# A change to a kernel

A Trainium2 kernel in raw Bass. Each change is traced through the code before it is run; then its result is given, and at the end why.

## The inputs

From the reference program:

~~~python
D_MODEL = 1024
BATCH = 1
SEQ = 256
DEPTH = 1
DA_HEADS = 4
DA_HEAD_DIM = 64
DA_WIDTH = DA_HEADS * 2 * DA_HEAD_DIM
SB_HEADS = 8
SB_HEAD_DIM = 64
SB_WIDTH = SB_HEADS * SB_HEAD_DIM
ROPE_THETA = 10000.0
Q_BLOCK = 128
IN_SIZES = (DA_WIDTH, DA_WIDTH, DA_WIDTH, SB_WIDTH, SB_WIDTH, SB_WIDTH, D_MODEL, D_MODEL)
IN_WIDTH = 3 * DA_WIDTH + 3 * SB_WIDTH + 2 * D_MODEL
N_EXPERTS = 32
TOP_K = 4
D_FF = D_MODEL
SWIGLU_LIMIT = 7.0
SWIGLU_ALPHA = 1.702
MOE_BLOCK = 256
NORM_EPS = 1e-5
kernel_name = "hybrid_diffattn_stickbreak_moe"
_drawn_inputs = setup_inputs
def setup_inputs(seed: int = 0) -> dict:
    key = jax.random.key(seed)
    ks = jax.random.split(key, 24)
    f32 = jnp.float32
    L, D, E, F = DEPTH, D_MODEL, N_EXPERTS, D_FF
    def nrm(k, shape, scale):
        return jax.random.normal(k, shape, f32) * scale
    return {
        "x": nrm(ks[0], (BATCH, SEQ, D), 1.0),
        "norm_mix_g": 1.0 + nrm(ks[1], (L, D), 0.01),
        "w_in": nrm(ks[2], (L, D, IN_WIDTH), D ** -0.5),
        "lambda_q1": nrm(ks[3], (L, DA_HEAD_DIM), 0.1),
        "lambda_k1": nrm(ks[4], (L, DA_HEAD_DIM), 0.1),
        "lambda_q2": nrm(ks[5], (L, DA_HEAD_DIM), 0.1),
        "lambda_k2": nrm(ks[6], (L, DA_HEAD_DIM), 0.1),
        "da_subln_g": 1.0 + nrm(ks[7], (L, 2 * DA_HEAD_DIM), 0.01),
        "w_da_out": nrm(ks[8], (L, DA_WIDTH, D), DA_WIDTH ** -0.5),
        "w_sb_out": nrm(ks[9], (L, SB_WIDTH, D), SB_WIDTH ** -0.5),
        "w_o": nrm(ks[10], (L, D, D), D ** -0.5),
        "norm_ffn_g": 1.0 + nrm(ks[11], (L, D), 0.01),
        "w_router": nrm(ks[12], (L, D, E), D ** -0.5),
        "b_router": nrm(ks[13], (L, E), 0.01),
        "w_gate": nrm(ks[14], (L, E, D, F), D ** -0.5),
        "b_gate": nrm(ks[15], (L, E, F), 0.01),
        "w_up": nrm(ks[16], (L, E, D, F), D ** -0.5),
        "b_up": nrm(ks[17], (L, E, F), 0.01),
        "w_down": nrm(ks[18], (L, E, F, D), F ** -0.5),
        "b_down": nrm(ks[19], (L, E, D), 0.01),
        "norm_final_g": 1.0 + nrm(ks[20], (D,), 0.01),
    }
def setup_inputs(seed=0):
    import zlib
    import numpy as np
    out = dict(_drawn_inputs(seed))
    spreads = {}
    factors = {'lambda_q2': 25.781,
     'da_subln_g': 3.667,
     'b_gate': 21.592,
     'b_up': 31.649,
     'b_down': 51.857,
     'norm_final_g': 200.0,
     'norm_ffn_g': 3.603,
     'b_router': 2.703}
    for name, (base, spread) in spreads.items():
        noise = np.random.default_rng([zlib.crc32(name.encode()), seed]).standard_normal(out[name].shape)
        drawn = base * np.exp(spread * noise) if base else spread * noise
        out[name] = __import__('jax').numpy.asarray(drawn.astype(out[name].dtype))
    for name, factor in factors.items():
        out[name] = (out[name] * factor).astype(out[name].dtype)
    return out
~~~

## The kernel

This version passes the check below. Parts that the changes do not touch are left out, as marked.

~~~python
from contextlib import ExitStack
import numpy as np
import concourse.bass as bass
import concourse.mybir as mybir
from concourse.alu_op_type import AluOpType as ALU
F32 = mybir.dt.float32
BF16 = mybir.dt.bfloat16
I32 = mybir.dt.int32
ACT = mybir.ActivationFunctionType
AX = mybir.AxisListType
P = 128
T = 256
NT = T // P
D = 1024
KC = D // P
# ... lines 16 to 18 left out
W512 = 512
E = 32
FF = 1024
TOP_K = 4
SLOTS = T // 4
ROUNDS = T // SLOTS
PAIRS = E // 2
PAIRS_PER_ITER = 2
ITERS = PAIRS // PAIRS_PER_ITER
SLOTS_AT_ALL = 12
SLOT_COLS = 4096
HEAD_LOADS = 14
LOADS_PER_PAIR = 12
# ... lines 32 to 36 left out
FIRST_COLS = T + W512
# ... lines 38 to 53 left out
def constants():
# ... lines 55 to 64 left out
    c[:, C_IOTA:C_IOTA + SLOTS] = 1.0 + np.arange(SLOTS)[None, :]
# ... lines 66 to 70 left out
    def __init__(self, engine, semaphore, base=0):
        self.engine, self.semaphore, self.base, self.n = engine, semaphore, base, 0
# ... lines 73 to 79 left out
HEAD_SLOT = {1: 1, 2: 2, 3: 3, 4: 4, 5: 5, 6: 6, 7: 7, 8: 1, 9: 2, 10: 3, 11: 5, 12: 4, 13: 6}
# ... lines 81 to 87 left out
STEP_COLS = {QA: 0, KA: 512, VA: 1024, QB: 1536, KB: 2048, VB: 2560, GA0: 3072, GA1: 3584, GB0: 4096, GB1: 4608}
DVE_STEPS_PER_ITER = 6
SC_PER_PAIR = 4
SC_AHEAD = SC_PER_PAIR - 1
SLOT_OF = [7, 1, 8, 0, 2, 9, 3, 5, 10, 4, 6, 11]
assert sorted(SLOT_OF) == list(range(SLOTS_AT_ALL))
# ... lines 94 to 99 stand in the diff
    with ctx:
        def sb(name, cols, dt=F32):
            return ctx.enter_context(nc.sbuf_tensor(name, [P, cols], dt))
        def sem(name):
            return ctx.enter_context(nc.semaphore(name))
        ring = sb("ring", SLOTS_AT_ALL * SLOT_COLS)
        def whole(s):
            at = SLOT_OF.index(s)
            return ring[:, at * SLOT_COLS:(at + 1) * SLOT_COLS]
        def unit(m):
            return ring[:, 2 * m * SLOT_COLS:2 * (m + 1) * SLOT_COLS]
        def slot(s, rows, cols):
            return whole(s).rearrange("p (c n) -> p c n", c=rows)
        x_t = sb("x", NT * D)
        xT_r = sb("xT", D)
        g_r = sb("g", D)
        r_va = sb("region_va", D)
        def carve(region, start, cols):
            return region[:, start:start + cols]
        r_kv = carve(whole(8), 0, 2048)
        cst2 = carve(whole(8), 2048, C_KEEP - C_SEED)
        lam_in = carve(whole(8), 2048 + C_KEEP - C_SEED, 256)
        rope_t = carve(whole(8), 2304 + C_KEEP - C_SEED, 2 * T)
        r_w = carve(whole(9), 0, 4 * (BLOCKS + SEG))
        r_wt = carve(whole(9), 4 * (BLOCKS + SEG), 768)
        r_qa = carve(whole(10), 0, 2048)
        r_ka = carve(whole(10), 2048, 1024)
        r_o = carve(whole(10), 3072, 1024)
        r_a1 = carve(whole(11), 0, 2048)
        r_a2 = carve(whole(11), 2048, 2048)
        r_ob = xT_r[:, :]
        r_tb = g_r[:, :]
        ident = sb("ident", P)[:, :]
        iota = sb("iota", SLOTS)[:, :]
# ... lines 134 to 136 left out
        g_ffn = sb("g_ffn", KC)
        g_sub = sb("g_sub", 1)
        br = sb("br", E)
        bias3 = sb("bias3", 2 * D, BF16)[:, :].rearrange("p (w n) -> p w n", w=2)
# ... lines 141 to 143 left out
        first = ring[:, SLOT_OF.index(10) * SLOT_COLS:SLOT_OF.index(10) * SLOT_COLS + KC + KC * FIRST_COLS]
# ... lines 145 to 164 left out
        g_s = o_s = g_r[:, :]
# ... lines 166 to 169 left out
        xT = xT_r[:, :].rearrange("p (c s) -> p c s", c=KC)
# ... lines 171 to 206 left out
        hTm = r_va[:, :].rearrange("p (c s) -> p c s", c=KC)
# ... lines 208 to 238 left out
        sel_r, gs_r, gT_r = sb("sel", NT * P), sb("gs", NT * P), sb("g_T", NT * P)
        s_sel = sel_r[:, :].rearrange("p (a s) -> p a s", a=NT)
        gs = gs_r[:, :].rearrange("p (a s) -> p a s", a=NT)
        g_T = gT_r[:, :]
        wr3 = gT_r[:, :].rearrange("p (c e) -> p c e", c=KC)
# ... lines 244 to 257 left out
        def bank(b, n=1):
            return ps[:, b * W512:(b + n) * W512]
        def seven_bank(k, g):
            return bank(seven_banks(k)[g])[:, 0:T].rearrange("p (f t) -> p f t", f=2)
        def pair_bank(q):
            return 2 * (q % 2)
        Y_B = 4
        slot_loaded = [sem(f"slot_loaded{s}") for s in range(SLOTS_AT_ALL)]
        unit_loaded = [sem(f"unit_loaded{m}") for m in range(UNITS)]
        third_even = sem("third_even")
# ... lines 268 to 277 stand in the diff
        ld_bd4, ld_gfin, ld_bias, ld_bias3 = sem("ld_bd4"), sem("ld_gfin"), sem("ld_bias"), sem("ld_bias3")
        stored = sem("stored")
        const_cast, zeroed = sem("const_cast"), sem("zeroed")
        dve_own, act_own = sem("dve_own"), sem("act_own")
        rstd_ready = sem("rstd_ready")
        squared, summed, sum_spread, rooted, hg_ready, h_ready = (sem(n) for n in (
# ... lines 284 to 301 left out
        rk_first, sel_first, gat_mid, xT_mid = sem("rk_first"), sem("sel_first"), sem("gat_mid"), sem("xT_mid")
# ... lines 303 to 306 left out
        sel_ready, oh_ready, gat_done, xT_ready, gat_first, xT_first = (sem(n) for n in (
            "sel_ready", "oh_ready", "gat_done", "xT_ready", "gat_first", "xT_first"))
        up_half = sem("up_half")
        g_clipped, gs_ready, gt_done, gt_ready, sig_ready, act_ready = (sem(n) for n in (
            "g_clipped", "gs_ready", "gt_done", "gt_ready", "sig_ready", "act_ready"))
        ht_done, hT_ready, down_done, o_ready, sc_done, y_added = (sem(n) for n in (
            "ht_done", "hT_ready", "down_done", "o_ready", "sc_done", "y_added"))
# ... lines 314 to 317 left out
        def rounds_after_first(engine, body, before=None, resume=None):
            engine.wait_ge(nr_ready, 1)
            rounds = engine.value_load(nr_i[0:1, 0:1], min_val=1, max_val=ROUNDS)
            with engine.If(rounds > 1):
                if resume:
                    resume()
                with engine.Fori(1, rounds) as r:
                    if before:
                        before(r)
                    with engine.Fori(0, ITERS) as i:
                        body(i, r * ITERS + i)
# ... lines 329 to 331 left out
        def _(sp_):
            def load_first():
                for c in range(KC):
                    lo = KC + c * FIRST_COLS if c else 0
                    hi = KC + (c + 1) * FIRST_COLS
                    sp_.dma_start(first[:, lo:hi], first_d[:, lo:hi]).then_inc(ld_first[c], 16)
            def small_loads():
                sp_.dma_start(cst2, const_d[:, C_SEED:C_KEEP]).then_inc(ld_const, 16)
                sp_.dma_start(rope_t, const_d[:, C_ROPE:C_ROPE + 2 * T]).then_inc(ld_const, 16)
                sp_.dma_start(iota, const_d[:, C_IOTA:C_IOTA + SLOTS]).then_inc(ld_const, 16)
# ... lines 342 to 348 left out
            def later_loads():
                sp_.dma_start(br[:, :], b_router[0].partition_broadcast(P)).then_inc(ld_router, 16)
                sp_.dma_start(wr3, w_router.rearrange("(c p) e -> p c e", c=KC)).then_inc(ld_router, 16)
# ... lines 352 to 357 left out
            for n in HEAD_ORDER:
# ... lines 359 to 361 left out
                    for a in range(NT):
                        sp_.dma_start(x3[:, a, :], x_d[a * P:(a + 1) * P, :]).then_inc(ld_x[a], 16)
                if n == 4:
                    sp_.wait_ge(step_done, QB + 1)
                if n == 8:
                    later_loads()
# ... lines 368 to 378 stand in the diff
            def load_unit(row, m):
                sp_.dma_start(unit(m), experts_v[bass.ds(row, 1)].rearrange("k p n -> (k p) n")
                              ).then_inc(unit_loaded[m], 16)
            def load_last(row):
                p = LOADS_PER_PAIR - 1
                for c, loaded in enumerate((last_rows, unit_loaded[UNITS - 1])):
                    cols = slice(c * (SLOT_COLS // 2), (c + 1) * (SLOT_COLS // 2))
                    from_cols = slice((2 + c) * (SLOT_COLS // 2), (3 + c) * (SLOT_COLS // 2))
                    sp_.dma_start(whole(SLOT_OF[p])[:, cols], experts_v[row][:, from_cols]).then_inc(loaded, 16)
            def load_iteration(i, it, opening=False, closing=False):
                for q in range(PAIRS_PER_ITER):
                    if i is None and q == 0:
                        continue
# ... lines 392 to 398 stand in the diff
                        if n == PAIRS_PER_ITER and m == 0:
                            for p, loaded in enumerate((third_even, unit_loaded[0])):
                                sp_.wait_ge(load_used, n * LOADS_PER_PAIR + p + 1)
                                load_columns(row, p, 0, SLOT_COLS, loaded)
                            continue
                        for p in (2 * m, 2 * m + 1):
                            if i is None and p < HALVED:
                                sp_.wait_ge(first_rows_used, p + 2 if p else 1)
# ... lines 407 to 423 stand in the diff
            slot_free = {7: (step_done, GA1 + 1), 1: (step_done, GB0 + 1), 8: (da_read, HEADS), 0: (step_done, GB1 + 1),
                         2: (step_done, GB1 + 1), 9: (tro, 1), 3: (yb_done, 7), 5: (ya_done, 7),
                         10: (mix_ready, 4), 6: (wo_done, 5), 11: (wo_done, 8)}
# ... lines 427 to 444 stand in the diff
            load_iteration(1, 1, opening=True)
            with sp_.Fori(2, ITERS - 1) as i:
                load_iteration(i, i)
            load_iteration(ITERS - 1, ITERS - 1, closing=True)
            rounds = rounds_after_first(sp_, load_iteration)
            sp_.wait_ge(ht_done, rounds * (2 * PAIRS))
            sp_.dma_start(gfin, norm_final_g.partition_broadcast(P)).then_inc(ld_gfin, 16)
            for a in range(NT):
                for half in range(2):
                    cols = slice(half * W512, (half + 1) * W512)
# ... lines 455 to 458 left out
        def _(pool):
# ... lines 460 to 478 left out
            for half in range(2):
                cols = slice(half * W512, (half + 1) * W512)
# ... lines 481 to 483 left out
        def _(act):
            own = Steps(act, act_own)
            act.dma_start(ident, const_d[:, C_ID:C_ID + P]).then_inc(ld_id, 16)
# ... lines 487 to 496 left out
            nc.scalar.activation(roots, bank(0)[:, 0:T], ACT.Sqrt, scale=1.0 / D, bias=eps).then_inc(rooted, 1)
# ... lines 498 to 625 left out
            nc.scalar.activation(std[:, 1:2], ssq[:, 1:2], ACT.Sqrt, scale=1.0 / D, bias=root_bias).then_inc(std2_ready, 1)
# ... lines 627 to 631 left out
            def expert_iteration(i, it):
                for q in range(PAIRS_PER_ITER):
                    n = it * PAIRS_PER_ITER + q
                    first, second = pair_bank(q), pair_bank(q + 1)
                    act.wait_ge(g_clipped, n + 1)
                    nc.scalar.activation(sg_s, g_s, ACT.Sigmoid, scale=ALPHA).then_inc(sig_ready, 1)
                    act.wait_ge(gt_done, n + 1)
                    nc.scalar.copy(g_T, bank(first)[:, 0:T]).then_inc(gt_ready, 1)
                    for b in range(2):
                        act.wait_ge(ht_done, n * 2 + b + 1)
                        nc.scalar.copy(hTm[:, 4 * b:4 * b + 4, :],
                                       bank(second + b).rearrange("p (c s) -> p c s", c=4)).then_inc(hT_ready, 1)
                    for b in range(2):
                        if b == 0:
                            act.wait_ge(down_done, n + 1)
                        else:
                            act.wait_ge(load_used, it * LOADS_PER_ITER + LOADS_PER_PAIR * (q + 2))
                        nc.scalar.copy(o_s[:, b * W512:(b + 1) * W512], bank(first + b)).then_inc(o_ready, 1)
# ... lines 650 to 670 left out
        def _(dve):
# ... lines 672 to 688 left out
            dve.wait_ge(hg_ready, KC)
# ... lines 690 to 722 left out
            def block_sums(k):
                i = SEVEN[k]
                (b11, b12), (b21, b22) = blocks_of(i)
                dve.wait_ge(slot_loaded[HEAD_SLOT[i]], 16 * head_turn(i))
# ... lines 727 to 866 left out
            dve.wait_ge(slot_loaded[HEAD_SLOT[10]], 16 * 2)
# ... lines 868 to 919 left out
            dve.wait_ge(slot_loaded[HEAD_SLOT[11]], 16 * 2)
            nc.vector.tensor_tensor(d12, d12, d11, ALU.subtract).then_inc(half_sums, 1)
            for half in range(2):
                dve.wait_ge(slot_loaded[HEAD_SLOT[12 + half]], 16 * 2)
# ... lines 924 to 948 left out
            def gate_stick(tokens, features):
                own.settle()
                to = corner(sgb, tokens, features)
                return nc.vector.tensor_tensor(to, corner(mixT, tokens, features), to, ALU.mult)
            def mix(tokens, features):
                to = corner(mixT, tokens, features)
# ... lines 955 to 957 left out
                nc.vector.tensor_tensor(to, to, corner(sgb, tokens, features), ALU.add).then_inc(mix_ready, 1)
# ... lines 959 to 1057 left out
            def one_hot(q, pair):
# ... lines 1059 to 1061 left out
                last.then_inc(oh_ready, 1)
# ... lines 1063 to 1135 left out
            last.then_inc(sel_ready, 1)
            rank(1, bank(4)[:, E:2 * E])
            def select(pair):
                for a in range(NT):
                    last = select_tokens(pair, a)
                last.then_inc(sel_ready, 1)
            def gathered(n_value, banks):
                for b in range(2):
                    dve.wait_ge(gat_done, n_value * 2 - 1 + b)
                    nc.vector.tensor_tensor(xT[:, 4 * b:4 * b + 4, :],
                                            bank(banks + b).rearrange("p (c s) -> p c s", c=4),
                                            g_ffn[:, 4 * b:4 * b + 4].unsqueeze(2).to_broadcast([P, 4, P]),
                                            ALU.mult).then_inc(xT_ready, 1)
# ... lines 1149 to 1184 left out
            def expert_iteration(i, it, closing=False):
                steps = Steps(dve, dve_own, it * DVE_STEPS_PER_ITER + base)
                for q in range(PAIRS_PER_ITER):
                    n = it * PAIRS_PER_ITER + q
                    pair = i * PAIRS_PER_ITER + q
                    first, second = pair_bank(q), pair_bank(q + 1)
                    dve.wait_ge(load_used, it * LOADS_PER_ITER + LOADS_PER_PAIR * (q + 1) + 4)
                    nc.vector.tensor_scalar(g_s, bank(first, 2), LIMIT, None, ALU.min).then_inc(g_clipped, 1)
                    for k in range(2):
                        for a in range(NT):
                            last = nc.vector.tensor_scalar(gs[:, a, k * SLOTS:(k + 1) * SLOTS], iota,
                                                           rkx[:, a, bass.ds(pair * 2 + k, 1)],
                                                           gx[:, a, bass.ds(pair * 2 + k, 1)], ALU.is_equal, ALU.mult)
                    last.then_inc(gs_ready, 1)
                    select(pair + 1)
                    one_hot((q + 1) % 2, pair + 1)
                    dve.wait_ge(sig_ready, n + 1)
                    steps.step(nc.vector.tensor_tensor(g_s, g_s, sg_s, ALU.mult))
                    steps.settle()
                    for half in range(2):
                        cols = slice(half * W512, (half + 1) * W512)
                        if half == 0:
                            dve.wait_ge(up_half, n + 1)
                        else:
                            dve.wait_ge(load_used, it * LOADS_PER_ITER + LOADS_PER_PAIR * (q + 1) + 8)
                        steps.step(nc.vector.tensor_scalar(u_s[:, cols], bank(second + half), LIMIT, -LIMIT, ALU.min,
                                                           ALU.max))
                        steps.settle()
                        nc.vector.scalar_tensor_tensor(out=g_s[:, cols], in0=u_s[:, cols], scalar=1.0, in1=g_s[:, cols],
                                                       op0=ALU.add, op1=ALU.mult).then_inc(act_ready, 1)
                    if not (closing and q == PAIRS_PER_ITER - 1):
                        gathered(n + 2, first)
                assert steps.n == DVE_STEPS_PER_ITER
            dve.wait_ge(sc_done, SC_AHEAD)
# ... lines 1219 to 1221 left out
            def next_round(r):
                nc.vector.tensor_scalar(rkx, rkx, -float(SLOTS), None, ALU.add).then_inc(rank_moved, 1)
# ... lines 1224 to 1227 left out
            def add_experts(a):
                for half in range(2):
                    cols = slice(half * W512, (half + 1) * W512)
                    dve.wait_ge(sc_done, rounds * (SC_PER_PAIR * PAIRS) + 2 * a + half)
# ... lines 1232 to 1253 left out
        def _(pe):
            mm = nc.tensor.matmul
            def wait_slot(n):
                pe.wait_ge(slot_loaded[HEAD_SLOT[n]], 16 * head_turn(n))
# ... lines 1258 to 1308 left out
            def spread_sum():
                pe.wait_ge(zeroed, 1)
                pe.wait_ge(summed, 1)
                mm(bank(0)[:, 0:T], ones, sums[0], start=True, stop=True).then_inc(sum_spread, 1)
# ... lines 1313 to 1321 left out
            def stick_scores(g):
                for hh in (0, 2):
# ... lines 1324 to 1326 left out
                    for c, rows, z in pair:
                        mm(z[:, T:BLOCKS], qbT[rows, c, P:T], kbT[rows, c, P:T], start=True, stop=True).then_inc(sb_z, 1)
# ... lines 1329 to 1395 left out
            def head_values(hd):
# ... lines 1397 to 1402 left out
                mm(o[:, P:T], w[:, T:BLOCKS], v[:, 1], start=True, stop=True).then_inc(da_o, 1)
# ... lines 1404 to 1516 left out
            def first_ranks(c):
                if c == 0:
                    pe.wait_ge(mask_ready, 1)
                    mm(bank(5)[:, 0:E], su_b[:, :], mask_b[:, 0, :], start=True, stop=True).then_inc(rk_first, 1)
# ... lines 1521 to 1529 left out
            def gather_first_tokens(part):
                b, chunks = GATHER_PARTS[part]
                for k, c in enumerate(chunks):
                    mm(bank(b)[:, k * P:(k + 1) * P], x3[:, 0, c * P:(c + 1) * P], s_sel[:, 0, :],
                       start=k == 0, stop=False, skip_group_check=True)
            def gather_second_tokens(part, done):
                b, chunks = GATHER_PARTS[part]
                for k, c in enumerate(chunks):
                    last = mm(bank(b)[:, k * P:(k + 1) * P], x3[:, 1, c * P:(c + 1) * P],
                              s_sel[:, 1, :], start=False, stop=True, skip_group_check=True)
                last.then_inc(done, 1)
            def first_bias(half):
                mm(bank(pair_bank(0) + half), oh[0][0:3 * E, :], bias3[0:3 * E, 0, half * W512:(half + 1) * W512],
                   start=True, stop=False, skip_group_check=True)
# ... lines 1544 to 1547 left out
            pe.wait_ge(oh_ready, 1)
            first_bias(1)
            pe.wait_ge(sel_first, 1)
            for part in range(3):
                gather_first_tokens(part)
            r = bank(4)
            pe.wait_ge(mask_ready, 2)
            mm(r[:, E:2 * E], one_b[:, :], mask_b[:, 0, :], start=True, stop=False).then_inc(load_used, LOADS_PER_PAIR)
            mm(r[:, E:2 * E], su_b[:, :], mask_b[:, 1, :], start=False, stop=True)
            mm(r[:, 2 * E:3 * E], one_b[:, :], mask_b[:, 0, :], start=True, stop=False)
            mm(r[:, 2 * E:3 * E], one_b[:, :], mask_b[:, 1, :], start=False, stop=True).then_inc(rk_done, 1)
            def gather(banks, chunks):
                for c in chunks:
                    for a in range(NT):
                        last = mm(bank(banks + c // 4)[:, (c % 4) * P:(c % 4 + 1) * P], x3[:, a, c * P:(c + 1) * P],
                                  s_sel[:, a, :], start=a == 0, stop=a == NT - 1)
                    if c % 4 == 3:
                        last.then_inc(gat_done, 1)
                return last
            def biases(n, which, banks):
                for half in range(2):
                    mm(bank(banks + half), oh[n % 2][0:3 * E, :], bias3[0:3 * E, which, half * W512:(half + 1) * W512],
                       start=True, stop=False, skip_group_check=True)
            first_bias(0)
            gather_first_tokens(3)
            pe.wait_ge(sel_ready, 1)
            for part in range(2):
                gather_second_tokens(part, gat_first)
            gather_second_tokens(2, gat_done)
            def spread_gates():
                pe.wait_ge(g4_ready, 1)
                nc.tensor.transpose(bank(5)[:, 0:P], gs_r[:, 0:P], ident).then_inc(g4_done, 1)
            def start_y():
                pe.wait_ge(gates_T_ready, 1)
                pe.wait_ge(ld_bd4, 16)
                for r in range(4):
# ... lines 1584 to 1718 stand in the diff
            rounds_after_first(pe, expert_iteration, resume=gather_again)
def rotary_columns():
    return np.arange(W512).reshape(2, 4, 2, HD // 2).transpose(0, 2, 1, 3).reshape(W512)
_PLAIN = ["lambda_q1", "lambda_k1", "lambda_q2", "lambda_k2", "da_subln_g"]
def by_partition(w, cols):
    return np.ascontiguousarray(w[:, cols].reshape(-1, P, cols.stop - cols.start).transpose(1, 0, 2)).reshape(P, -1)
def head_weights(a):
    out = np.empty((HEAD_LOADS, P, SLOT_COLS), np.float32)
    for n, step in enumerate(STEP_OF_SLOT):
        c0 = STEP_COLS[step]
        if step in (QA, KA):
            out[n] = by_partition(a["w_in"][:, c0 + rotary_columns()], slice(0, W512))
        elif step != QB:
            out[n] = by_partition(a["w_in"], slice(c0, c0 + W512))
    out[10] = by_partition(a["w_sb_out"], slice(0, D))
    out[11] = by_partition(a["w_da_out"], slice(0, D))
    for half in range(2):
        out[12 + half] = by_partition(a["w_o"], slice(half * W512, (half + 1) * W512))
    return out[1:].reshape((HEAD_LOADS - 1) * P, SLOT_COLS)
def first_operands(a):
    x_cols = by_partition(a["x"].reshape(T, D)[::-1].T, slice(0, T)).reshape(P, KC, T)
    w_cols = by_partition(a["w_in"], slice(STEP_COLS[QB], STEP_COLS[QB] + W512)).reshape(P, KC, W512)
    gains = a["norm_mix_g"].reshape(KC, P).T
    return np.concatenate([gains, np.concatenate([x_cols, w_cols], 2).reshape(P, KC * FIRST_COLS)], 1)
def expert_weights(a):
    out = np.empty((PAIRS, 3, 2, P, 4, 2, D), np.float32)
    for w, name in enumerate(("w_gate", "w_up", "w_down")):
        out[:, w] = a[name].reshape(PAIRS, 2, 2, 4, P, D).transpose(0, 2, 4, 3, 1, 5)
    return out.reshape(PAIRS * UNITS * P, 2 * SLOT_COLS)
def kernel(**inputs):
# ... lines 1749 to 1758 left out
    give("x", a["x"].reshape(T, D)[::-1])
# ... lines 1760 to 1777 left out
~~~

## The check

Each version is built for the chip and then run in the instruction-level simulator with its race detector on. The run must end, and the outputs must be finite and agree with the reference within bounds. A version can fail by a data race, a semaphore race, a deadlock, NaN or inf, wrong values, a read of memory that it has not written, or a refusal by the build. The simulator fills memory that was never written with NaN and refuses most reads of bytes that still belong to an earlier tile.

## Change 1, to the kernel above

~~~diff
--- before.py
+++ after.py
@@ -94,6 +94,9 @@
 UNITS = LOADS_PER_PAIR // 2
 START_FILL = 8
 HALVED = 5
+SECOND_PAIR_LOADS = [5, 4, 3, 2, 2, 2]
+def unit_count(n, m):
+    return (n - 1 + SECOND_PAIR_LOADS[m]) * 16
 def build(nc, x_d, first_d, lam_q1, lam_k1, lam_q2, lam_k2, subln_g, norm_ffn_g, w_router, b_router, b_gate, b_up,
           b_down4, norm_final_g, head_d, experts_d, const_d, out_d):
     ctx = ExitStack()
@@ -268,10 +271,9 @@
         ld_first, last_rows = [sem(f"ld_first{c}") for c in range(KC)], sem("last_rows")
         load_used = sem("load_used")
         early_rows, first_rows_used = sem("early_rows"), sem("first_rows_used")
-        early_lower, early_columns = sem("early_lower"), sem("early_columns")
+        early_lower = sem("early_lower")
         w_sums, m_sums, out_read = sem("w_sums"), sem("m_sums"), sem("out_read")
         half_sums, out_copied, blocks_used = sem("half_sums"), sem("out_copied"), sem("blocks_used")
-        early_half = [sem(f"early_half{p}") for p in range(HALVED)]
         ld_x = [sem(f"ld_x{a}") for a in range(NT)]
         ld_id, ld_const, ld_const2 = sem("ld_id"), sem("ld_const"), sem("ld_const2")
         ld_vectors, ld_router = sem("ld_vectors"), sem("ld_router")
@@ -368,11 +370,11 @@
                 if n in HEAD_BEFORE:
                     sp_.wait_ge(step_done, HEAD_BEFORE[n] + 1)
                 sp_.dma_start(whole(HEAD_SLOT[n]), head_v[n - 1]).then_inc(slot_loaded[HEAD_SLOT[n]], 16)
-            def load_half(row, p):
+            def load_half(row, p, first_pair=False):
                 m, odd = divmod(p, 2)
                 cols = slice(odd * SLOT_COLS, (odd + 1) * SLOT_COLS)
                 sp_.dma_start(whole(SLOT_OF[p]), experts_v[row][:, cols]
-                              ).then_inc(unit_loaded[m] if odd else slot_loaded[SLOT_OF[p]], 16)
+                              ).then_inc(unit_loaded[m] if odd and not first_pair else slot_loaded[SLOT_OF[p]], 16)
             def load_columns(row, p, lo, hi, loaded):
                 at = (p % 2) * SLOT_COLS
                 sp_.dma_start(whole(SLOT_OF[p])[:, lo:hi], experts_v[row][:, at + lo:at + hi]).then_inc(loaded, 16)
@@ -392,7 +394,7 @@
                     n = it * PAIRS_PER_ITER + q
                     for m in range(UNITS):
                         row = ((0 if i is None else i) * PAIRS_PER_ITER + q) * UNITS + m
-                        if not (closing or i is None or (opening and n == PAIRS_PER_ITER and m == 0)):
+                        if not (closing and q or i is None or (opening and n == PAIRS_PER_ITER and m == 0)):
                             sp_.wait_ge(load_used, n * LOADS_PER_PAIR + 2 * m + 2)
                             load_unit(row, m)
                             continue
@@ -407,17 +409,18 @@
                                 if p == 0:
                                     to, from_ = (r[:, 0:2 * D].rearrange("p (k n) -> p k n", k=2)
                                                  for r in (whole(SLOT_OF[p]), experts_v[row]))
-                                    sp_.dma_start(to[:, :, 0:W512], from_[:, :, 0:W512]).then_inc(early_columns, 16)
+                                    sp_.dma_start(to[:, :, 0:W512], from_[:, :, 0:W512]).then_inc(unit_loaded[m], 16)
                                     sp_.wait_ge(first_rows_used, 2)
-                                    sp_.dma_start(to[:, :, W512:D], from_[:, :, W512:D]).then_inc(early_half[p], 16)
+                                    sp_.dma_start(to[:, :, W512:D], from_[:, :, W512:D]).then_inc(unit_loaded[m], 16)
                                 else:
-                                    load_columns(row, p, 0, SLOT_COLS // 2, early_half[p])
+                                    load_columns(row, p, 0, SLOT_COLS // 2, unit_loaded[m])
                                 sp_.wait_ge(load_used, n * LOADS_PER_PAIR + p + 1)
-                                load_columns(row, p, SLOT_COLS // 2, SLOT_COLS,
-                                             unit_loaded[m] if p % 2 else slot_loaded[SLOT_OF[p]])
+                                load_columns(row, p, SLOT_COLS // 2, SLOT_COLS, unit_loaded[m])
                                 continue
                             sp_.wait_ge(load_used, n * LOADS_PER_PAIR + p + 1)
-                            if n == PAIRS - 1 and p == LOADS_PER_PAIR - 1:
+                            if i is None:
+                                load_columns(row, p, 0, SLOT_COLS, unit_loaded[m])
+                            elif p == LOADS_PER_PAIR - 1:
                                 load_last(row)
                             else:
                                 load_half(row, p)
@@ -427,18 +430,17 @@
             lower, upper = SLOT_OF.index(HEAD_SLOT[12]), SLOT_OF.index(HEAD_SLOT[13])
             for p in range(lower):
                 sp_.wait_ge(*slot_free[SLOT_OF[p]])
-                load_half(p // 2, p)
+                load_half(p // 2, p, first_pair=True)
             sp_.wait_ge(mix_ready, 4)
             load_columns(UNITS - 1, LOADS_PER_PAIR - 1, SLOT_COLS // 2, SLOT_COLS, early_rows)
             sp_.wait_ge(*slot_free[HEAD_SLOT[13]])
-            load_half(upper // 2, upper)
+            load_half(upper // 2, upper, first_pair=True)
             sp_.wait_ge(wo_done, 6)
             load_columns(lower // 2, lower, 0, SLOT_COLS // 2, early_lower)
             sp_.wait_ge(wo_done, 8)
-            load_columns(lower // 2, lower, SLOT_COLS // 2, SLOT_COLS,
-                         unit_loaded[lower // 2] if lower % 2 else slot_loaded[HEAD_SLOT[12]])
+            load_columns(lower // 2, lower, SLOT_COLS // 2, SLOT_COLS, slot_loaded[HEAD_SLOT[12]])
             sp_.wait_ge(*slot_free[SLOT_OF[LOADS_PER_PAIR - 1]])
-            load_columns(UNITS - 1, LOADS_PER_PAIR - 1, 0, SLOT_COLS // 2, unit_loaded[UNITS - 1])
+            load_columns(UNITS - 1, LOADS_PER_PAIR - 1, 0, SLOT_COLS // 2, slot_loaded[SLOT_OF[LOADS_PER_PAIR - 1]])
             sp_.wait_ge(rt_done, 2)
             sp_.dma_start(bd4, b_down4).then_inc(ld_bd4, 16)
             load_iteration(None, 0)
@@ -1584,135 +1586,135 @@
                     rows = slice(r * E, (r + 1) * E)
                     last = mm(bank(Y_B + r), gates_T[rows, :], bd4[rows, :], start=True, stop=True)
                 last.then_inc(sc_done, SC_AHEAD)
-            def expert_iteration(i, it, opening=False, closing=False):
-                for q in range(PAIRS_PER_ITER):
-                    n = it * PAIRS_PER_ITER + q
-                    first_pair, last_pair = opening and q == 0, closing and q == PAIRS_PER_ITER - 1
-                    first, second = pair_bank(q), pair_bank(q + 1)
-                    def loaded(m):
-                        s = SLOT_OF[m]
-                        if opening and q == 1 and m < HALVED:
-                            pe.wait_ge(early_half[m], 16)
-                            if m == 0:
-                                pe.wait_ge(early_columns, 16)
-                        if first_pair and m == LOADS_PER_PAIR - 1:
-                            pe.wait_ge(early_rows, 16)
-                        if first_pair and s == HEAD_SLOT[12]:
-                            pe.wait_ge(early_lower, 16)
-                        if m % 2 == 0 and (opening or closing):
-                            before = list(HEAD_SLOT.values()).count(s)
-                            pe.wait_ge(slot_loaded[s], (before + (1 if opening else 3) + q) * 16)
-                        elif last_pair and m == LOADS_PER_PAIR - 1:
+            def expert_pair(n, q, first_pair=False, last_pair=False):
+                first, second = pair_bank(q), pair_bank(q + 1)
+                def loaded(m):
+                    s = SLOT_OF[m]
+                    if first_pair and m == LOADS_PER_PAIR - 1:
+                        pe.wait_ge(early_rows, 16)
+                    if first_pair and s == HEAD_SLOT[12]:
+                        pe.wait_ge(early_lower, 16)
+                    if first_pair or last_pair:
+                        before = list(HEAD_SLOT.values()).count(s)
+                        if first_pair or m % 2 == 0:
+                            pe.wait_ge(slot_loaded[s], (before + (1 if first_pair else 2)) * 16)
+                        elif m == LOADS_PER_PAIR - 1:
                             pe.wait_ge(last_rows, 16)
                         else:
-                            if m == 0:
-                                pe.wait_ge(third_even, 16)
-                            pe.wait_ge(unit_loaded[m // 2], (n + 1) * 16)
-                        return whole(s).rearrange("p (c k n) -> p c k n", k=2, c=2)
-                    def gate_or_up(which, banks):
-                        if which == 1 or not first_pair:
-                            biases(q, which, banks)
-                        for m in range(4):
-                            w = loaded(4 * which + m)
-                            if which == 0 and m == 3 and first_pair:
-                                spread_gates()
-                            if which == 0 and first_pair:
-                                pe.wait_ge(*((xT_first, 1), (xT_ready, 1), (xT_mid, 1), (xT_ready, 2))[m])
-                            elif which == 0 and m % 2 == 0:
-                                pe.wait_ge(xT_ready, n * 2 + 1 + m // 2)
-                            by_half = which == 1 and m == 3
-                            for c, half in (((0, 0), (1, 0), (0, 1), (1, 1)) if by_half else
-                                            ((0, 0), (0, 1), (1, 0), (1, 1))):
-                                if first_pair and which == 0 and (c, half) == (1, 0):
-                                    if m == 0:
-                                        pe.wait_ge(xT_first, 2)
-                                    if m == 1:
-                                        gather_second_tokens(3, gat_mid)
-                                    if m == 2:
-                                        gather_first_tokens(4)
-                                        gather_second_tokens(4, gat_done)
-                                for k in range(2):
-                                    rows = slice(k * SLOTS, (k + 1) * SLOTS)
-                                    last = mm(bank(banks + half)[rows, :], xT[:, 2 * m + c, rows],
-                                              w[:, c, k, half * W512:(half + 1) * W512], start=False,
-                                              stop=m == 3 and c == 1, skip_group_check=True)
-                                if by_half and (c, half) == (1, 0):
-                                    last.then_inc(up_half, 1)
-                                if first_pair and (4 * which + m < HALVED and (c, half) == (0, 1) or
-                                                   4 * which + m == 0 and (c, half) == (0, 0)):
-                                    last.then_inc(first_rows_used, 1)
-                            last.then_inc(load_used, 1)
-                            if which == 1 and m == 1:
-                                transpose_gates()
-                    def transpose_gates():
-                        pe.wait_ge(gs_ready, n + 1)
-                        for a in range(NT):
-                            last = nc.tensor.transpose(bank(first)[:, a * P:(a + 1) * P], gs[:, a, :], ident)
-                        last.then_inc(gt_done, 1)
-                    pe.wait_ge(oh_ready, n + 1)
-                    def gather_next():
-                        pe.wait_ge(sel_ready, n + 2)
-                        gather(first, range(KC))
-                    gate_or_up(0, first)
-                    if first_pair:
-                        start_y()
-                    gate_or_up(1, second)
-                    pe.wait_ge(gt_ready, n + 1)
-                    if q == 1 and not last_pair:
-                        gather_next()
-                    def transpose_hidden(b):
-                        pe.wait_ge(act_ready, n * 2 + b + 1)
-                        for c in range(4 * b, 4 * b + 4):
-                            last = nc.tensor.transpose(bank(second + b)[:, (c % 4) * P:(c % 4 + 1) * P],
-                                                       g_s[:, c * P:(c + 1) * P], ident)
-                        last.then_inc(ht_done, 1)
-                    transpose_hidden(0)
-                    if q == 1 and not last_pair:
-                        pe.wait_ge(xT_ready, n * 2 + 4)
-                    def down(w, m, half, c):
-                        for k in range(2):
-                            rows = slice(k * SLOTS, (k + 1) * SLOTS)
-                            last = mm(bank(first + half)[rows, :], hTm[:, 2 * m + c, rows],
-                                      w[:, c, k, half * W512:(half + 1) * W512], start=m == 0 and c == 0,
-                                      stop=m == 3 and c == 1, skip_group_check=True)
-                        return last
-                    def scatter(a, half):
-                        if a == 0:
-                            pe.wait_ge(o_ready, n * 2 + half + 1)
-                        mm(bank(Y_B + 2 * a + half), g_T[:, a * P:(a + 1) * P], o_s[:, half * W512:(half + 1) * W512],
-                           start=False, stop=True, skip_group_check=True).then_inc(sc_done, 1)
-                    for m in range(3):
-                        w = loaded(8 + m)
-                        pe.wait_ge(hT_ready, n * 2 + m // 2 + 1)
-                        for c in range(2):
-                            for half in range(2):
-                                last = down(w, m, half, c)
+                            pe.wait_ge(unit_loaded[m // 2], unit_count(n, m // 2))
+                    elif m % 2 == 0:
+                        if m == 0 and q == 0:
+                            pe.wait_ge(third_even, 16)
+                        pe.wait_ge(unit_loaded[m // 2], unit_count(n, m // 2))
+                    return whole(s).rearrange("p (c k n) -> p c k n", k=2, c=2)
+                def gate_or_up(which, banks):
+                    if which == 1 or not first_pair:
+                        biases(q, which, banks)
+                    for m in range(4):
+                        w = loaded(4 * which + m)
+                        if which == 0 and m == 3 and first_pair:
+                            spread_gates()
+                        if which == 0 and first_pair:
+                            pe.wait_ge(*((xT_first, 1), (xT_ready, 1), (xT_mid, 1), (xT_ready, 2))[m])
+                        elif which == 0 and m % 2 == 0:
+                            pe.wait_ge(xT_ready, n * 2 + 1 + m // 2)
+                        by_half = which == 1 and m == 3
+                        for c, half in (((0, 0), (1, 0), (0, 1), (1, 1)) if by_half else
+                                        ((0, 0), (0, 1), (1, 0), (1, 1))):
+                            if first_pair and which == 0 and (c, half) == (1, 0):
+                                if m == 0:
+                                    pe.wait_ge(xT_first, 2)
+                                if m == 1:
+                                    gather_second_tokens(3, gat_mid)
+                                if m == 2:
+                                    gather_first_tokens(4)
+                                    gather_second_tokens(4, gat_done)
+                            for k in range(2):
+                                rows = slice(k * SLOTS, (k + 1) * SLOTS)
+                                last = mm(bank(banks + half)[rows, :], xT[:, 2 * m + c, rows],
+                                          w[:, c, k, half * W512:(half + 1) * W512], start=False,
+                                          stop=m == 3 and c == 1, skip_group_check=True)
+                            if by_half and (c, half) == (1, 0):
+                                last.then_inc(up_half, 1)
+                            if first_pair and (4 * which + m < HALVED and (c, half) == (0, 1) or
+                                               4 * which + m == 0 and (c, half) == (0, 0)):
+                                last.then_inc(first_rows_used, 1)
                         last.then_inc(load_used, 1)
-                        if m == 0:
-                            transpose_hidden(1)
-                    w = loaded(11)
-                    if last_pair:
-                        down(w, 3, 0, 0)
-                        down(w, 3, 1, 0)
-                        pe.wait_ge(unit_loaded[UNITS - 1], (n + 1) * 16)
-                        down(w, 3, 0, 1).then_inc(down_done, 1)
-                        down(w, 3, 1, 1).then_inc(load_used, 1)
-                    else:
-                        for c in range(2):
-                            last = down(w, 3, 0, c)
-                        last.then_inc(down_done, 1)
-                        for c in range(2):
-                            last = down(w, 3, 1, c)
-                        last.then_inc(load_used, 1)
+                        if which == 1 and m == 1:
+                            transpose_gates()
+                def transpose_gates():
+                    pe.wait_ge(gs_ready, n + 1)
                     for a in range(NT):
+                        last = nc.tensor.transpose(bank(first)[:, a * P:(a + 1) * P], gs[:, a, :], ident)
+                    last.then_inc(gt_done, 1)
+                pe.wait_ge(oh_ready, n + 1)
+                def gather_next():
+                    pe.wait_ge(sel_ready, n + 2)
+                    gather(first, range(KC))
+                gate_or_up(0, first)
+                if first_pair:
+                    start_y()
+                gate_or_up(1, second)
+                pe.wait_ge(gt_ready, n + 1)
+                if q == 1 and not last_pair:
+                    gather_next()
+                def transpose_hidden(b):
+                    pe.wait_ge(act_ready, n * 2 + b + 1)
+                    for c in range(4 * b, 4 * b + 4):
+                        last = nc.tensor.transpose(bank(second + b)[:, (c % 4) * P:(c % 4 + 1) * P],
+                                                   g_s[:, c * P:(c + 1) * P], ident)
+                    last.then_inc(ht_done, 1)
+                transpose_hidden(0)
+                if q == 1 and not last_pair:
+                    pe.wait_ge(xT_ready, n * 2 + 4)
+                def down(w, m, half, c):
+                    for k in range(2):
+                        rows = slice(k * SLOTS, (k + 1) * SLOTS)
+                        last = mm(bank(first + half)[rows, :], hTm[:, 2 * m + c, rows],
+                                  w[:, c, k, half * W512:(half + 1) * W512], start=m == 0 and c == 0,
+                                  stop=m == 3 and c == 1, skip_group_check=True)
+                    return last
+                def scatter(a, half):
+                    if a == 0:
+                        pe.wait_ge(o_ready, n * 2 + half + 1)
+                    mm(bank(Y_B + 2 * a + half), g_T[:, a * P:(a + 1) * P], o_s[:, half * W512:(half + 1) * W512],
+                       start=False, stop=True, skip_group_check=True).then_inc(sc_done, 1)
+                for m in range(3):
+                    w = loaded(8 + m)
+                    pe.wait_ge(hT_ready, n * 2 + m // 2 + 1)
+                    for c in range(2):
                         for half in range(2):
-                            scatter(a, half)
-                    if q == 0:
-                        gather_next()
-            expert_iteration(0, 0, opening=True)
-            with pe.Fori(1, ITERS - 1) as i:
-                expert_iteration(i, i)
-            expert_iteration(ITERS - 1, ITERS - 1, closing=True)
+                            last = down(w, m, half, c)
+                    last.then_inc(load_used, 1)
+                    if m == 0:
+                        transpose_hidden(1)
+                w = loaded(11)
+                if last_pair:
+                    down(w, 3, 0, 0)
+                    down(w, 3, 1, 0)
+                    pe.wait_ge(unit_loaded[UNITS - 1], unit_count(n, UNITS - 1))
+                    down(w, 3, 0, 1).then_inc(down_done, 1)
+                    down(w, 3, 1, 1).then_inc(load_used, 1)
+                else:
+                    for c in range(2):
+                        last = down(w, 3, 0, c)
+                    last.then_inc(down_done, 1)
+                    for c in range(2):
+                        last = down(w, 3, 1, c)
+                    last.then_inc(load_used, 1)
+                for a in range(NT):
+                    for half in range(2):
+                        scatter(a, half)
+                if q == 0:
+                    gather_next()
+            def expert_iteration(i, it):
+                for q in range(PAIRS_PER_ITER):
+                    expert_pair(it * PAIRS_PER_ITER + q, q)
+            expert_pair(0, 0, first_pair=True)
+            with pe.Fori(0, ITERS - 1) as i:
+                expert_pair(i * PAIRS_PER_ITER + 1, 1)
+                expert_pair(i * PAIRS_PER_ITER + 2, 0)
+            expert_pair(PAIRS - 1, 1, last_pair=True)
             def gather_again():
                 pe.wait_ge(sel_ready, PAIRS + 1)
                 gather(pair_bank(1), range(KC))
~~~

### Trace

1. Hunks in order.
   - H1 adds `SECOND_PAIR_LOADS` and `unit_count`.
   - H2 drops the semaphores `early_columns` and `early_half`.
   - H3 gives `load_half` a `first_pair` flag that sends odd loads to `slot_loaded`.
   - H4 makes only the `q == 1` half of the closing iteration load by halves.
   - H5 moves all second-pair loads to `unit_loaded[m]` and alters the `load_last` condition.
   - H6 sends the pair 0 loads to `slot_loaded`.
   - H7 turns the PE iteration into `expert_pair`, with pair 0 peeled, a loop over pairs 1 to 14, and pair 15 peeled.

2. H1 against H5, pair 1 (`load_iteration(None, 0)`, q=1, n=1). Every unit falls past the `load_unit` branch, since `i is None`.
   - p=0 issues columns `0:W512`, then `W512:D`, then the upper half: 3 DMAs on `unit_loaded[0]`. p=1 issues two, so unit 0 totals 5.
   - p=2 and p=3 give 2+2=4. p=4 gives 2 and p=5 (not below HALVED) gives 1, so 3. Units 3, 4, 5 give 2 each.
   - The list is `[5, 4, 3, 2, 2, 2]`, an exact match. `unit_count(1, m)` is therefore 80, 64, 48, 32, 32, 32.

3. Several DMAs now share one semaphore in flight. The Trainium skill's DMA page warns that a partial total can be filled by a later DMA's early increments. Can 80 be reached by anything but the five? The sixth increment of `unit_loaded[0]` comes from pair 2, p=1, after `load_used` reaches 2*12+2=26. `load_used` starts at 12 (the `then_inc(load_used, LOADS_PER_PAIR)`), pair 0 brings it to 24, and pair 1's m=0 and m=1 bring 25 and 26. PE has by then passed its wait at 80. For unit 2, `load_unit` of pair 2 waits 24+6=30, after pair 1's m=5. PE waits only for the full total, never an intermediate one. No foreign increment can meet it.

4. Pair 2, `load_iteration(1, 1, opening=True)`, q=0, n=2. Unit 0 takes the branch with `third_even` for p=0 and `unit_loaded[0]` for p=1: total 6. `unit_count(2, 0)` = (1+5)*16 = 96. PE also waits `third_even` at 16 under `m == 0 and q == 0`, first met at pair 2. Units 1 to 5 gain one `load_unit` each: 5, 4, 3, 3, 3, against (1+4), (1+3), (1+2). Equal.

5. Middle and closing. Pairs 3 to 13 add one per unit. H4 with closing and q=0: `closing and q` is 0, so pair 14 goes through `load_unit`, with integer rows, as the opening call already had. Unit 0 after pair 14 is 5+13=18, and `unit_count(14, 0)` is 18*16. Pair 15 has q=1, so halves: even p on `slot_loaded`, odd p on `unit_loaded`, p=11 through `load_last`. `unit_count(15, 0)` = 19*16 against 18+1. Unit 5: 2+13+1=16 against 14+2=16. The PE wait before `down(w, 3, 0, 1)` uses that, and `last_rows` at 16 covers the first half.

6. `slot_loaded` in the peeled pairs. Pair 0 waits `(before + 1) * 16` for all m. Each of p=0..8 and p=10 makes one increment through `load_half(..., first_pair=True)`. p=9 (slot 4, `lower`=9) makes one, with `early_lower` for its other half. p=11 (slot 11) makes one, with `early_rows` for its other half. `before` is 1 for slot 7; 2 for 1, 2, 3, 4, 5 and 6; 0 for 8, 0, 9, 10 and 11. Pair 15 waits `before + 2` on even m: slots 7, 8, 2, 3, 10, 6 received one head group, one pair 0 load, one pair 15 load, since pair 1 no longer touches them. The old `+3` becomes `+2` correctly.

7. Does the extra increment on the odd slots disturb head waits? Slots 1, 5 and 4 gain a third. DVE waits `slot_loaded[HEAD_SLOT[11]], 16 * 2` on slot 5, and the same on slot 4. Their pair 0 loads are issued only after `ya_done` 7 for slot 5 and `wo_done` 8 for slot 4. These gates already had to stand after every head reader, because the DMA overwrites the slot's bytes. So the second head load has landed before the third starts, and 32 cannot be filled by the third. The lines producing `ya_done` and `wo_done` are left out, but the gates themselves are untouched.

8. Is every old data wait replaced? Pair 1 formerly waited `early_half`, `early_columns`, and slot or unit semaphores. Now at even m it waits the full unit total, so odd m (including `loaded(11)`) needs none. A wait at m=0 also demands p=1, whose last part needs `load_used` 12+1+1=14, met by pair 0's m=1. Unit 5 needs `load_used` 24, which is pair 0 finished. PE has finished pair 0's matmuls before pair 1, so no cycle arises. `first_rows_used` reaches 6, one extra plus five; the largest SP wait is p+2=6 at p=4.

9. WAR on the slots: `load_unit` of pair 14 waits `14*12 + 2m + 2`, so pair 13 has released both p=2m and 2m+1 (13*12+12+2m+2, the same number). `unit(m)` spans positions 2m and 2m+1, and `whole(SLOT_OF[p])` is position p. The direct-column loads of pair 1, `load_columns(row, p, 0, SLOT_COLS, ...)`, take source columns `at` to `at+4096`, identical to `load_half`.

10. H7 loop. Pair 0, then i=0: pairs 1 (q=1) and 2 (q=0); i=6: pairs 13 and 14; then pair 15 with q=1. Parity agrees with q, so `pair_bank`, `oh[n % 2]` through `biases(q, ...)`, and `gather_next` placement alternate as DVE and ACT expect with their unchanged n. Pair 0 (q=0) gathers for pair 1 after its scatter; pair 1 gathers pair 2 before `transpose_hidden(0)`. Is `n - 1` legal on a register expression? DVE's printed `n_value * 2 - 1 + b` subtracts from one in a wait already. At i=0 the value is 0, not negative.

11. Further rounds. SP runs `load_iteration(i, it)` with no flags: all `load_unit`. PE runs `expert_iteration(i, it)`, both pairs unpeeled. n=16, unit 0: 15+5=20 against 19+1. `third_even` stays at 16, so its repeat is satisfied. `it` is multiplied outside the flags, so `n == PAIRS_PER_ITER` is never evaluated on a register: `opening` short-circuits it, and the non-unit branch is entered only with integers.

12. Leftover names: no printed line outside the changed ones uses `early_half` or `early_columns`. Lines left out cannot be checked for them. New operands for the engines: none; only DMA targets and semaphores changed.

13. Weighing. All counts agree for first, second, third, middle, last and later-round pairs, and every reused total of `unit_loaded` is gated by `load_used`. The riskiest new access is pair 1's matmul read of slots 7 and 1 behind one shared `unit_loaded[0]` at 80; it is closed by the SP wait for `load_used` 26 before the sixth increment. The forecast is that the version passes.

Verdict before the run: it passes the check (chance of passing: 91 in 100).

### Result

The version passed the check. It also gave the right result on a Trainium2 chip.

## Why change 1 passed

A near version failed with a semaphore race:

~~~text
SemaphoreRace: SP (I-140) increments semaphore 112:unit_loaded0 from 16 to 32 and is not ordered after PE (I-3032)'s wait for it >= 16, which can be met by SP (I-112) (incremented it to 16) and also by this update: on hardware the wait may pass after either.
~~~

From that version to this one:

~~~diff
--- before.py
+++ after.py
@@ -97,5 +97,5 @@
 SECOND_PAIR_LOADS = [5, 4, 3, 2, 2, 2]
 def unit_count(n, m):
-    return (n + SECOND_PAIR_LOADS[m]) * 16
+    return (n - 1 + SECOND_PAIR_LOADS[m]) * 16
 def build(nc, x_d, first_d, lam_q1, lam_k1, lam_q2, lam_k2, subln_g, norm_ffn_g, w_router, b_router, b_gate, b_up,
           b_down4, norm_final_g, head_d, experts_d, const_d, out_d):
@@ -371,9 +371,9 @@
                     sp_.wait_ge(step_done, HEAD_BEFORE[n] + 1)
                 sp_.dma_start(whole(HEAD_SLOT[n]), head_v[n - 1]).then_inc(slot_loaded[HEAD_SLOT[n]], 16)
-            def load_half(row, p):
+            def load_half(row, p, first_pair=False):
                 m, odd = divmod(p, 2)
                 cols = slice(odd * SLOT_COLS, (odd + 1) * SLOT_COLS)
                 sp_.dma_start(whole(SLOT_OF[p]), experts_v[row][:, cols]
-                              ).then_inc(unit_loaded[m] if odd else slot_loaded[SLOT_OF[p]], 16)
+                              ).then_inc(unit_loaded[m] if odd and not first_pair else slot_loaded[SLOT_OF[p]], 16)
             def load_columns(row, p, lo, hi, loaded):
                 at = (p % 2) * SLOT_COLS
@@ -431,16 +431,15 @@
             for p in range(lower):
                 sp_.wait_ge(*slot_free[SLOT_OF[p]])
-                load_half(p // 2, p)
+                load_half(p // 2, p, first_pair=True)
             sp_.wait_ge(mix_ready, 4)
             load_columns(UNITS - 1, LOADS_PER_PAIR - 1, SLOT_COLS // 2, SLOT_COLS, early_rows)
             sp_.wait_ge(*slot_free[HEAD_SLOT[13]])
-            load_half(upper // 2, upper)
+            load_half(upper // 2, upper, first_pair=True)
             sp_.wait_ge(wo_done, 6)
             load_columns(lower // 2, lower, 0, SLOT_COLS // 2, early_lower)
             sp_.wait_ge(wo_done, 8)
-            load_columns(lower // 2, lower, SLOT_COLS // 2, SLOT_COLS,
-                         unit_loaded[lower // 2] if lower % 2 else slot_loaded[HEAD_SLOT[12]])
+            load_columns(lower // 2, lower, SLOT_COLS // 2, SLOT_COLS, slot_loaded[HEAD_SLOT[12]])
             sp_.wait_ge(*slot_free[SLOT_OF[LOADS_PER_PAIR - 1]])
-            load_columns(UNITS - 1, LOADS_PER_PAIR - 1, 0, SLOT_COLS // 2, unit_loaded[UNITS - 1])
+            load_columns(UNITS - 1, LOADS_PER_PAIR - 1, 0, SLOT_COLS // 2, slot_loaded[SLOT_OF[LOADS_PER_PAIR - 1]])
             sp_.wait_ge(rt_done, 2)
             sp_.dma_start(bd4, b_down4).then_inc(ld_bd4, 16)
@@ -1598,10 +1597,10 @@
                     if first_pair or last_pair:
                         before = list(HEAD_SLOT.values()).count(s)
-                        if m % 2 == 0:
+                        if first_pair or m % 2 == 0:
                             pe.wait_ge(slot_loaded[s], (before + (1 if first_pair else 2)) * 16)
-                        elif last_pair and m == LOADS_PER_PAIR - 1:
+                        elif m == LOADS_PER_PAIR - 1:
                             pe.wait_ge(last_rows, 16)
                         else:
-                            pe.wait_ge(unit_loaded[m // 2], 16 if first_pair else unit_count(n, m // 2))
+                            pe.wait_ge(unit_loaded[m // 2], unit_count(n, m // 2))
                     elif m % 2 == 0:
                         if m == 0 and q == 0:
~~~

The weak place is the hand-over from pair 0 to pair 1. Pair 1's first DMA into `whole(SLOT_OF[0])` waits only for `first_rows_used` 1. The first matmul group of pair 0's m=0 gives that, before PE reaches its m=1 load wait. That DMA increments `unit_loaded[0]`.

In the near version, `load_half` also put pair 0's p=1 load on `unit_loaded[0]`, and PE waited `16 if first_pair`. The message says that SP I-112 raises it to 16 and SP I-140 raises it to 32 without being ordered after PE I-3032's wait. In that version's code the first increment of `unit_loaded[0]`, I-112, is pair 0's p=1 load, and the second, I-140, is pair 1's `to[:, :, 0:W512]` DMA. With DMA increments, as here, a wait is refused when an increment that it did not count is ordered neither after the wait nor after the increments that it counted; the message names such an increment.

Here `if odd and not first_pair`, `if first_pair or m % 2 == 0` and the two changed `load_columns` calls keep pair 0 off `unit_loaded`. The first five increments of `unit_loaded[0]` are pair 1's, and PE's first wait on it is for all five: `unit_count(1, 0)` = (0+5)*16 = 80. The sixth belongs to pair 2's p=1 and needs `load_used` 24+2 = 26, reached after pair 1's m=1. The kernel before change 1 kept pair 1's early parts on `early_columns` and `early_half`.

The trace in hindsight. The forecast was right. Steps 2, 3 and 6 decide it: five increments against 80, the sixth behind `load_used` 26, and pair 0 on `slot_loaded`. None of them says that pair 1's first DMA may start before pair 0's m=1 wait, so H6's purpose stays unnamed.

Step 12 is false in "only DMA targets and semaphores changed": H7 also replaces `pe.Fori(1, ITERS - 1)` with `pe.Fori(0, ITERS - 1)` and peels pairs 0 and 15, as step 10 itself traces. Step 6 is false in "The old `+3` becomes `+2`" and in its reason: the old wait of pair 15 was `before + 3 + q`, which is `before + 4`, and the loads that left `slot_loaded` are those of pair 1 and, by H4, of pair 14. Its "one head group" is also loose, since by its own line slots 8 and 10 have no head load. Its new total, `before + 2`, is right. In step 7, `wo_done` 8 gates only the half of slot 4 that increments `slot_loaded`; the other half, on `early_lower`, is issued after `wo_done` 6.

Step 7's "already had to stand after every head reader" leans on left-out lines, and step 12 admits the same for leftover names. The result settles both doubts for this check, and the legality of `n - 1` in a wait.

To carry over. When loads of successive turns are merged onto one semaphore, check whether the next turn's earliest DMA may be issued before the last wait of the previous turn on that semaphore; if it may, the two turns need different semaphores, or that DMA must be held back until after the wait or until after the increments that the wait counts, or the wait must count every such early DMA too.
